# A change to a kernel

A Trainium2 kernel in Tile for eight cores. Each change is traced through the code before it is run; then its result is given, and at the end why.

## The inputs

From the reference program:

~~~python
D_MODEL = 2048
BATCH = 1
SEQ = 256
DEPTH = 1
CHUNK = 64
N_MEM = 256
POOL_WINDOWS = (2, 4, 8, 16)
POOL_GROUPS = len(POOL_WINDOWS)
POOL_WIDTH = D_MODEL
POOL_GROUP_DIM = POOL_WIDTH // POOL_GROUPS
SSD_EXPAND = 2
SSD_INNER = SSD_EXPAND * D_MODEL
SSD_HEAD_DIM = 64
SSD_HEADS = SSD_INNER // SSD_HEAD_DIM
SSD_GROUPS = 8
SSD_STATE = 128
SSD_CONV = 4
SSD_CONV_DIM = SSD_INNER + 2 * SSD_GROUPS * SSD_STATE
N_BRANCH = 2
IN_COLS = POOL_WIDTH + SSD_INNER + SSD_CONV_DIM + SSD_HEADS + N_BRANCH * D_MODEL
X_HEADS = 4
X_HEAD_DIM = 128
X_WIDTH = X_HEADS * X_HEAD_DIM
D_FF = 5632
EPS = 1e-6
kernel_name = "hybrid_pool_ssd_macaron_sandwich_block"
~~~

The reference program's inputs, by name, type and shape, before any split over the cores:

~~~text
x: bfloat16 [1, 256, 2048]
mem: bfloat16 [1, 256, 2048]
ffn1_pre_g: bfloat16 [1, 2048]
ffn1_w1: bfloat16 [1, 2048, 5632]
ffn1_w3: bfloat16 [1, 2048, 5632]
ffn1_w2: bfloat16 [1, 5632, 2048]
ffn1_post_g: bfloat16 [1, 2048]
mix_pre_g: bfloat16 [1, 2048]
w_in: bfloat16 [1, 2048, 16448]
b_gate: bfloat16 [1, 4096]
pool_w: bfloat16 [1, 4, 512, 512]
pool_scale: bfloat16 [1, 2048]
w_pool_out: bfloat16 [1, 2048, 2048]
conv_w: bfloat16 [1, 4, 6144]
conv_b: bfloat16 [1, 6144]
dt_bias: bfloat16 [1, 64]
a_log: bfloat16 [1, 64]
d_skip: bfloat16 [1, 64]
ssd_norm_g: bfloat16 [1, 4096]
w_ssd_out: bfloat16 [1, 4096, 2048]
w_mix_out: bfloat16 [1, 2048, 2048]
mix_post_g: bfloat16 [1, 2048]
xattn_pre_g: bfloat16 [1, 2048]
mem_norm_g: bfloat16 [1, 2048]
w_q: bfloat16 [1, 2048, 512]
w_k: bfloat16 [1, 2048, 512]
w_v: bfloat16 [1, 2048, 512]
w_xo: bfloat16 [1, 512, 2048]
xattn_post_g: bfloat16 [1, 2048]
ffn2_pre_g: bfloat16 [1, 2048]
ffn2_w1: bfloat16 [1, 2048, 5632]
ffn2_w3: bfloat16 [1, 2048, 5632]
ffn2_w2: bfloat16 [1, 5632, 2048]
ffn2_post_g: bfloat16 [1, 2048]
~~~

## The kernel

This version passes the check below. Parts that the changes do not touch are left out, as marked.

~~~python
import numpy as np
import ml_dtypes
import concourse.bass as bass
from concourse import mybir
BF = mybir.dt.bfloat16
F32 = mybir.dt.float32
H = mybir.dt.float16
I32 = mybir.dt.int32
ALU = mybir.AluOpType
ACT = mybir.ActivationFunctionType
AX = mybir.AxisListType
GROUPS = [list(range(8))]
ALL = ("core_a", "core_b", "hbm")
EPS = 1e-6
D = 2048
# ... lines 16 to 21 left out
def input_shard_spec():
    return {
# ... lines 24 to 27 left out
        "ffn2_w1": (None, None, ALL),
        "ffn2_w3": (None, None, ALL),
        "ffn2_w2": (None, ALL, None),
        "pool_w": (None, ("core_a", "core_b"), "hbm", None),
# ... lines 32 to 42 left out
def _consts():
    i = np.arange(128)
    ident = np.eye(128)
    upper = (i[:, None] <= i[None, :]).astype(np.float32)
    strict = (i[:, None] > i[None, :]).astype(np.float32)
    ones = np.ones((128, 128))
    sel = (i[:, None] % 16 == np.arange(16)[None, :]).astype(np.float32)
    c = np.concatenate([ident, upper, strict, ones, ones / D, ones / 512.0, sel], axis=1)
    return c.astype(np.float16)
def _pool_table():
    t = np.arange(256)
    out = np.zeros((8, 128, 3, 128), np.float32)
    for pid in range(8):
        w = (2, 4, 8, 16)[pid // 2]
        lo = np.maximum(t + 1 - w, 0)
        cnt = (t + 1 - lo).astype(np.float32)
        s = np.arange(256)
        m = ((s[:, None] <= t[None, :]) & (s[:, None] >= lo[None, :])) / cnt[None, :]
        m = m - np.eye(256)
# ... lines 62 to 64 left out
    return out.reshape(8 * 128, 3 * 128).astype(np.float16)
def kernel(tc, ins, outs):
    with tc.sbuf_pool(name="sb", bufs=1) as sb, tc.psum_pool(name="pp", bufs=8) as pp:
        Kernel(tc, ins, outs, sb, pp).build()
class Order:
    def __init__(self):
        self.now, self.tasks, self.events, self.pending = 0.0, [], {}, []
    def add(self, rank, gen):
        self.tasks.append([rank, gen, self.now, None])
    def fire(self, name, delay):
        self.pending.append((name, delay))
    def run(self):
        while self.tasks:
            def usable(t):
                return max(t[2], self.events.get(t[3], 1e9) if t[3] else 0.0)
            ready = [t for t in self.tasks if usable(t) <= self.now]
            if not ready:
                self.now = min(usable(t) for t in self.tasks)
                assert self.now < 1e8, [t[3] for t in self.tasks]
# ... lines 84 to 93 left out
                r = (0.0, 0.0)
            self.now += r[0]
            t[2] = self.now + r[1]
            for n, d in self.pending:
                self.events[n] = self.now + d
            self.pending = []
class Kernel:
# ... lines 101 to 107 stand in the diff
        full = 512 if dtype == F32 else 1024
        t = self.pp.tile([128, full], dtype, name=name, tag="ps")
        v = t[0:shape[0], 0:n]
        if len(shape) == 3:
            v = v.rearrange("p (a b) -> p a b", a=shape[1])
        return v
    def big(self, name, dtype=H):
        return self.sb.tile([128, 2048], dtype, name=name, tag="big4", bufs=BIG)
    def wt(self, name):
        return self.sb.tile([128, 8320], BF, name=name, tag="wt", bufs=NWT)
    def t2k(self, name, dtype=F32):
        n = 512 if dtype == F32 else 1024
        return self.sb.tile([128, n], dtype, name=name, tag="t2k", bufs=5)
    def t1k(self, name, dtype=H):
        n = 256 if dtype == F32 else 512
        return self.sb.tile([128, n], dtype, name=name, tag="t1k", bufs=7)
    def mm(self, out, lhsT, rhs, start, stop, after=None):
        r = self.nc.tensor.matmul(out, lhsT, rhs, start=start, stop=stop, skip_group_check=True)
        if after is not None:
            self.tc.add_manual_dep(
# ... lines 128 to 153 stand in the diff
            for o, i in pairs:
                n += cc.remote_dma_broadcast_einops(o, i, remote_sem=r, repeat=repeat, rearrange=rearrange, sizes=sizes)
            cc.wait_inc(r, n, acquire=[o for o, _ in pairs])
    def setup(self):
        nc, sb, ins = self.nc, self.sb, self.ins
        pg = nc.gpsimd.partition_id()
        ctab = nc.inline_tensor(_consts(), name="ctab")
# ... lines 161 to 167 left out
        self.identB = sb.tile([128, 128], BF, name="identB")
        nc.vector.tensor_copy(self.identB[:], self.ident)
        self.selB = sb.tile([128, 16], BF, name="selB")
        nc.vector.tensor_copy(self.selB[:], self.sel)
        self.onesDB = sb.tile([128, 128], BF, name="onesDB")
        nc.vector.tensor_copy(self.onesDB[:], self.onesD)
        self.ones512B = sb.tile([128, 128], BF, name="ones512B")
        nc.vector.tensor_copy(self.ones512B[:], self.ones512)
        self.gT = sb.tile([128, 8, 16], F32, name="gT")
        names = ["ffn1_pre_g", "ffn1_post_g", "mix_pre_g", "mix_post_g", "xattn_pre_g", "xattn_post_g", "ffn2_pre_g", "ffn2_post_g"]
        self.g = {nme: self.gT[:, v, :] for v, nme in enumerate(names)}
        row0 = sb.tile([16, 128], BF, name="row0", tag="t256", bufs=3)
        nc.scalar.dma_start(row0[:], ins[names[0]][0, :].rearrange("(k p) -> k p", p=128))
        p0 = self.ps([128, 16], BF, "gps0")
        nc.tensor.transpose(p0, row0[:], self.identB[0:16, 0:16])
        nc.vector.tensor_copy(self.gT[:, 0, :], p0)
        rows = sb.tile([128, 128], BF, name="rows", tag="t256", bufs=3)
        for v, nme in enumerate(names):
            if v:
                nc.gpsimd.dma_start(rows[(v - 1) * 16:v * 16, :], ins[nme][0, :].rearrange("(k p) -> k p", p=128))
        rows2 = sb.tile([128, 128], BF, name="rows2", tag="t256", bufs=3)
        nc.gpsimd.memset(rows2[:], 0.0)
        memg = sb.tile([128, 16], BF, name="memg")
        nc.gpsimd.dma_start(memg[:], ins["mem_norm_g"][0, :].rearrange("(p k) -> p k", p=128))
        self.memg = sb.tile([128, 16], F32, name="memgf")
        cw = ins["conv_w"][0]
# ... lines 194 to 198 left out
        nc.gpsimd.dma_start(rows2[40:44, :], ins["ssd_norm_g"][0, :].rearrange("(k p) -> k p", p=128))
        nc.gpsimd.dma_start(rows2[44:48, :], ins["pool_scale"][0, :].rearrange("(k p) -> k p", p=128))
        bt = sb.tile([64, 128], BF, name="biasR")
        nc.gpsimd.memset(bt[:], 0.0)
        cb, bg = ins["conv_b"], ins["b_gate"]
        for r, src in ((0, cb[:, bass.ds(pg * 512, 512)]), (4, cb[:, bass.ds(4096 + pg * 128, 128)]),
# ... lines 205 to 207 left out
            nc.gpsimd.dma_start(bt[r:r + v.shape[0], :], v)
        hv = sb.tile([128, 3, 8], BF, name="hv")
        for i, nme in enumerate(("dt_bias", "a_log", "d_skip")):
            nc.gpsimd.dma_start(hv[:, i, :], ins[nme][0, :].partition_broadcast(128))
        self.Mp = sb.tile([128, 3, 128], H, name="Mp")
        nc.gpsimd.dma_start(self.Mp[:].rearrange("p a b -> p (a b)"), ptab[bass.ds(pg * 128, 128), :])
        xo = sb.tile([32, 2048], BF, name="xo", tag="big4", bufs=BIG)
        for h in range(2):
            nc.gpsimd.dma_start(xo[h * 16:(h + 1) * 16, :], ins["x"][0, bass.ds(h * 128 + pg * 16, 16), :])
        self.memgb = memg
        self.pre = rows, rows2, bt, hv, xo
    def setup2(self):
        nc, sb = self.nc, self.sb
        rows, rows2, bt, hv, xo = self.pre
        p1 = self.ps([128, 112], BF, "gps")
# ... lines 223 to 225 left out
        p2 = self.ps([128, 128], BF, "gps2")
# ... lines 227 to 231 left out
        for nme in ("ffn1_post_g", "ffn2_post_g"):
            nc.vector.tensor_scalar(self.g[nme], self.g[nme], 0.5, None, ALU.mult)
        nc.vector.tensor_scalar(bt[0:32, :], bt[0:32, :], 0.5, None, ALU.mult)
# ... lines 235 to 238 left out
        nc.vector.tensor_scalar(self.negA[:], self.negA[:], -1.0, None, ALU.mult)
        self.hD = sb.tile([128, 8], F32, name="hD")
        nc.vector.tensor_scalar(self.hD[:], hv[:, 2, :], 1.0, None, ALU.mult)
        self.diag = sb.tile([128, 24, 128], BF, name="diag")
        for j in range(4):
            for i in range(6):
                col = 16 + j * 4 + i if i < 4 else (32 + j if i == 4 else 36 + j)
                nc.vector.tensor_scalar(self.diag[:, j * 6 + i, :], self.identB[:], self.vT[:, col:col + 1], 0.5, ALU.mult, ALU.mult)
        p3 = self.ps([128, 16, 32], BF, "xops")
# ... lines 248 to 250 left out
        for h in range(2):
            t = sb.tile([128, 16, 16], F32, name=f"hT{h}")
            nc.vector.tensor_copy(t[:], p3[:, :, h * 16:(h + 1) * 16])
            self.hT.append(t)
    def row_stats(self, src, name):
        xt = src
        sq = self.big(name + "sq", BF)
        ss = self.sb.tile([128, 2], F32, name=name + "ss", tag="ss2", bufs=3)
        self.nc.scalar.activation(sq[:], xt, ACT.Square, accum_out=ss[:, 0:1])
        return ss
    def row_scale(self, src, ss, name):
        self.rsqrt(ss[:, 1:2], ss[:, 0:1], 1.0 / D)
        xn = self.big(name + "n")
        self.nc.vector.tensor_scalar(xn[:], src, ss[:, 1:2], None, ALU.mult)
        return xn
    def row_flip(self, xn, dst, gain, name, cs=range(4), strided=False):
        nc = self.nc
        for c in cs:
            p = self.ps([128, 4, 128], H, name + "T")
            for k in range(4):
                kk = c * 4 + k
                nc.tensor.transpose(p[:, k, :], xn[:].rearrange("t (p k) -> t k p", k=16)[:, kk, :] if strided
                                    else xn[:, kk * 128:(kk + 1) * 128], self.ident)
            if c % 2 == 0:
                nc.vector.tensor_tensor(dst[:, c * 4:c * 4 + 4, :], p, self.bc(gain[:, c * 4:c * 4 + 4], 2, 128), ALU.mult)
            else:
                for k in range(4):
                    kk = c * 4 + k
                    nc.scalar.activation(dst[:, kk, :], p[:, k, :], ACT.Copy, scale=gain[:, kk:kk + 1])
    def load_w13(self, w1, w3, gs=(0, 1, 2)):
        if 0 in gs:
            self.wgs.append([])
        for g in gs:
            if g == 2:
                continue
            t = self.wt(f"wg{g}")[:, 0:8192].rearrange("p (k n) -> p k n", k=16)
            for k in range(0, 16, 4):
                for i, w in enumerate((w1, w3)):
                    self.load(t[:, k:k + 4, i * 256:(i + 1) * 256],
                              w[0, k * 128:(k + 4) * 128, g * 256:(g + 1) * 256].rearrange("(k p) n -> p k n", p=128))
            self.wgs[-1].append(t)
        if 2 not in gs:
            return
        t = self.wt("wg2")[:, 0:6144].rearrange("p (k n) -> p k n", k=16)
        for k in (slice(0, 8), slice(8, 16)):
            r1, r3 = (w[0].rearrange("(k p) n -> p k n", p=128)[:, k, :] for w in (w1, w3))
            self.load(t[:, k, 0:192], r1[:, :, 512:704])
            self.load(t[:, k, 192:384], r3[:, :, 512:704])
        self.wgs[-1].append(t)
    def load_w2(self, w2):
        ts = [self.wt(f"w2{i}")[:, 0:6144].rearrange("p (k n) -> p k n", k=3) for i in range(2)]
        for k in range(5):
            self.load(ts[k // 3][:, k % 3, :], w2[0, k * 128:(k + 1) * 128, :])
        self.load(ts[1][0:64, 2, :], w2[0, 640:704, :])
        self.w2s.append([ts[k // 3][:, k % 3, :] if k < 5 else ts[1][0:64, 2, :] for k in range(6)])
# ... lines 306 to 308 left out
    def gate_pair(self, a, b, hid):
        nc = self.nc
        shape = list(a.shape)
        n = int(np.prod(shape[1:]))
        th = self.t1k("th", F32)[0:shape[0], 0:n]
        if len(shape) == 3:
            th = th.rearrange("p (a b) -> p a b", a=shape[1])
        nc.scalar.activation(th, a, ACT.Tanh, scale=0.5)
        nc.vector.scalar_tensor_tensor(th, th, 1.0, a, ALU.add, ALU.mult)
        nc.vector.scalar_tensor_tensor(hid, th, 0.5, b, ALU.mult, ALU.mult)
    def tail_pair(self, a, hid4, hid5):
        nc = self.nc
        n = a[0].shape[1]
# ... lines 322 to 328 left out
    def up_both(self, xT, g):
        hid = self.hid1
        if g < 2:
            accs = [self.ps([128, 2, 256], name=f"acc{j}") for j in range(2)]
            first = [None, None]
            for k in range(KT):
                for j in range(2):
                    for i in range(2):
                        r = self.mm(accs[j][:, i, :], self.wcol(g, k, j, i), xT[:, k, :], start=(k == 0 and i == 0),
                                    stop=(k == KT - 1), after=first[j])
# ... lines 339 to 342 left out
        a = [self.ps([128, 256], name=f"acc{j}") for j in range(3)]
# ... lines 344 to 347 left out
    def ffn_up(self, h, u):
        hid = self.hid2[:, :, h * 128:(h + 1) * 128]
        for g in range(3):
            acc = self.ps([128, 4, 128], name="acc")
# ... lines 352 to 360 left out
    def down(self, h, lhs, ws, name, dtype=H, scale=1.0):
        f = self.big(name, dtype)
        n = len(ws)
        for cg in range(4):
            p = self.ps([128, 512], name=name + "ps")
            for k, w in enumerate(ws):
                q = w.shape[0]
                self.mm(p, lhs[0:q, k, :], w[:, cg * 512:(cg + 1) * 512], start=(k == 0), stop=(k == n - 1))
            if cg % 2 == 0:
                self.nc.vector.tensor_scalar(f[:, cg * 512:(cg + 1) * 512], p, scale, None, ALU.mult)
            else:
                self.nc.scalar.activation(f[:, cg * 512:(cg + 1) * 512], p, ACT.Copy, scale=scale)
# ... lines 373 to 379 stand in the diff
    def ush(u, k):
        return u[:].rearrange("p (r k t) -> p r k t", r=8, k=16)[:, :, k, :]
    def reduce_tokens(self, h, dtype=H):
        rv = self.rv[h]
        sel = self.sel if dtype == H else self.selB[:]
        p = self.ps([128, 16, 16], name="fT")
        for k in range(KT):
            self.mm(p[:, k, :], rv[:, k * 128:(k + 1) * 128], sel, start=True, stop=True)
        return p
    def meansq(self, sq):
        p = self.ps([128, 16], name="ssq")
        for k in range(KT):
            self.mm(p, self.onesDB[:], sq[:, k, :], start=(k == 0), stop=(k == KT - 1))
        return p
    def rsqrt(self, out, in_, scale=1.0):
        v = self.nc.vector
        n = int(np.prod(out.shape[1:]))
        x = self.sb.tile([128, 128], F32, name="nx", tag="nx", bufs=1)[0:out.shape[0], 0:n]
        q = self.sb.tile([128, 128], F32, name="nq", tag="nq", bufs=1)[0:out.shape[0], 0:n]
        v.tensor_scalar(x, in_, scale, EPS, ALU.mult, ALU.add)
        v.tensor_scalar(out.bitcast(I32), x.bitcast(I32), -0.5, 1597463007.0, ALU.mult, ALU.add)
        for _ in range(2):
            v.tensor_tensor(q, out, out, ALU.mult)
            v.scalar_tensor_tensor(q, q, -0.5, x, ALU.mult, ALU.mult)
            v.scalar_tensor_tensor(out, q, 1.5, out, ALU.add, ALU.mult)
    def rstd(self, p, eps, n=16):
        r = self.sb.tile([128, 16], F32, name="rstd", tag="rstd", bufs=4)
        self.rsqrt(r[:, 0:n], p)
        return r
    def bnd_tile(self, name, dtype=F32):
        return self.sb.tile([128, 16, 16], dtype, name=name, tag="bf" if dtype == F32 else "bb", bufs=3)
    def post_norm(self, p, h, gpost):
        nc = self.nc
        sq = self.bnd_tile("sq", BF)
        nc.scalar.activation(sq[:], p, ACT.Square)
        fg = self.bnd_tile("fg")
        nc.vector.tensor_tensor(fg[:], p, self.bc(gpost, 2, 16), ALU.mult)
        yield 0.42, 1.0
        r = self.rstd(self.meansq(sq), EPS)
        nc.vector.tensor_tensor(fg[:], fg[:], self.bc(r[:], 1, 16), ALU.mult)
        nc.vector.tensor_tensor(self.hT[h][:], self.hT[h][:], fg[:], ALU.add)
    def pre_norm(self, h, gpre, dtype=H):
        nc = self.nc
        sq = self.bnd_tile("sq2", BF)
        nc.scalar.activation(sq[:], self.hT[h][:], ACT.Square)
        hg = self.bnd_tile("hg")
        nc.vector.tensor_tensor(hg[:], self.hT[h][:], self.bc(gpre, 2, 16), ALU.mult)
        yield 0.42, 3.6
        r = self.rstd(self.meansq(sq), EPS)
        u = self.bnd_tile("u", dtype)
        nc.vector.tensor_tensor(u[:], hg[:], self.bc(r[:], 1, 16), ALU.mult)
# ... lines 431 to 437 stand in the diff
        yield f"rs{h}"
        p = self.reduce_tokens(h)
        yield from self.post_norm(p, h, self.g["ffn1_post_g"])
        yield from self.pre_norm(h, self.g["mix_pre_g"])
        self.gather_u(h)
        yield 0.42, 0.0
    def load_kv(self, part):
        ins = self.ins
        if part == 0:
            t = self.wt("kvw")
            self.memr = t[:, 4096:6144]
# ... lines 449 to 454 stand in the diff
        self.mt = self.big("memT")
        ss = self.row_stats(self.memr, "mem")
        self.memn = self.row_scale(self.memr, ss, "mem")
    def memory_kv(self, part):
        nc, sb = self.nc, self.sb
        mv = self.mt[:].rearrange("p (k t) -> p k t", k=16)
        for c in () if part else range(2):
            self.row_flip(self.memn, mv, self.memg, "mem", (2 * c, 2 * c + 1), True)
            yield 0.55, 0.0
        if not part:
            return
        kv = sb.tile([128, 2, 128], H, name="kv")
        for i in range(2):
            wv = self.wkv[i]
            p = self.ps([128, 128], name="kvps")
            for k in range(KT):
                if i == 0:
                    self.mm(p, wv[:, k, :], mv[:, k, :], start=(k == 0), stop=(k == KT - 1))
                else:
                    self.mm(p, mv[:, k, :], wv[:, k, :], start=(k == 0), stop=(k == KT - 1))
            nc.vector.tensor_copy(kv[:, i, :], p)
# ... lines 476 to 516 stand in the diff
            self.load(self.wmix[k], ins["w_mix_out"][0, k * 128:(k + 1) * 128, :])
    def silu(self, acc, dst, n, half):
        nc = self.nc
        th = self.t2k("th2")[:, 0:n * 128].rearrange("p (a b) -> p a b", a=n)
        nc.scalar.activation(th, acc, ACT.Tanh, scale=half)
        nc.vector.scalar_tensor_tensor(dst, th, 1.0, acc, ALU.add, ALU.mult)
    def cols(self, name, h, n, w, o, bias=None):
        u = self.us[h]
        p = self.ps([128, n, 128], name=name)
        self.acc[name] = p
        for i in range(n):
            if bias is not None:
                self.bias_mm(p[:, i, :], bias + i)
            for k in range(KT):
                self.mm(p[:, i, :], w[:, k, o + i * 128:o + (i + 1) * 128], self.ush(u, k),
                        start=(bias is None and k == 0), stop=(k == KT - 1))
            if i < n - 1:
                yield 1.06, 0.0
    def proj(self, h):
        nc, sb, st, order = self.nc, self.sb, self.st[h], self.order
        u = self.us[h]
        xb = sb.tile([128, 6, 131], H, name=f"xb{h}", tag="xb", bufs=2)
        if h == 0:
            nc.gpsimd.memset(xb[:, :, 0:3], 0.0)
# ... lines 541 to 546 stand in the diff
        nc.vector.tensor_copy(uc[:].rearrange("p (k r t) -> p r k t", k=16, r=8),
                              u[:].rearrange("p (r k t) -> p r k t", r=8, k=16))
        order.fire(f"bc{h}", 0.6)
        yield 1.06, 0.0
        p = self.ps([128, 264], name="pdt")
        for k in range(KT):
            self.mm(p, uc[:, k * 128:(k + 1) * 128], self.wbc[:, k, 256:520], start=(k == 0), stop=(k == KT - 1))
        pN = sb.tile([128, 256], H, name=f"pN{h}", tag="pN", bufs=2)
        dt = sb.tile([128, 4, 8], F32, name=f"dt{h}", tag="dt", bufs=2)
        nc.vector.tensor_tensor(dt[:, 0, :], p[:, 256:264], self.dtb, ALU.add)
# ... lines 557 to 559 left out
        nc.vector.scalar_tensor_tensor(dt[:, 0, :], dt[:, 0, :], 0.0, dt[:, 1, :], ALU.max, ALU.add)
        nc.vector.tensor_tensor(dt[:, 2, :], dt[:, 0, :], self.negA[:], ALU.mult)
        nc.scalar.copy(pN[:], p[:, 0:256])
        ua = self.t2k("ua", H)
        uav = ua[:].rearrange("p (a b) -> p a b", a=8)
        for r in range(8):
            nc.vector.tensor_scalar(uav[:, r, :], self.U, dt[:, 2, r:r + 1], None, ALU.mult)
        ab = sb.tile([128, 8], H, name="ab", tag="ab", bufs=2)
        nc.vector.tensor_copy(ab[:], dt[:, 2, :])
# ... lines 569 to 579 stand in the diff
        st["zs"] = zs
        order.fire(f"z{h}", 1.5)
        yield 1.06, 0.0
    def proj_gates(self, h):
        yield from self.cols("gt", h, 4, self.wga, 0, bias=32)
        tg = self.t2k("tg")
        self.nc.scalar.activation(tg[:], self.acc["gt"].rearrange("p a b -> p (a b)"), ACT.Tanh, scale=0.5)
        self.st[h]["tg"] = tg
        self.order.fire(f"g{h}", 1.0)
        yield 1.06, 0.0
    def pool(self, h):
        nc, st = self.nc, self.st
        yield f"dt{h}"
        p = self.ps([128, 2, 128], name="poolps")
# ... lines 594 to 601 left out
        nc.scalar.copy(pT[:], p)
        yield 0.2, 0.6
        q = self.ps([128, 4, 128], name="mixps")
        for j in range(4):
            for i in range(2):
                self.mm(q[:, j, :], self.pw[:, i, j * 128:(j + 1) * 128], pT[:, i, :], start=(i == 0), stop=(i == 1))
        mx = self.t1k("mx")
        mxv = mx[:].rearrange("p (a b) -> p a b", a=4)
# ... lines 610 to 616 stand in the diff
    def ssd(self, h):
        nc, sb, st = self.nc, self.sb, self.st
        s = st[h]
        sT = sb.tile([128, 6, 128], H, name=f"sT{h}", tag="sT", bufs=2)
        s["sT"] = sT
        s["w"] = []
        def conv(i0, n):
            cv = self.ps([128, n, 128], name="cv")
# ... lines 625 to 630 left out
        def decay(srcs, cb, name):
            e = self.t2k(name, H)
            ev = e[:].rearrange("p (a b) -> p a b", a=8)
            for b in range(2):
                p = self.ps([128, 4, 128], name=name + "ps")
# ... lines 636 to 638 left out
            nc.vector.tensor_tensor(ev, ev, self.bc(cb, 1, 8), ALU.mult)
            return ev
        yield f"bc{h}"
        conv(4, 2)
        yield 0.66, 1.2
        p = self.ps([128, 128], name="cb")
        self.mm(p, sT[:, 4, :], sT[:, 5, :], start=True, stop=True)
        cbm = sb.tile([128, 128], H, name="cbm", tag="t256", bufs=3)
        nc.vector.tensor_tensor(cbm[:], p, self.mask, ALU.mult)
        if h == 1:
            p = self.ps([128, 128], name="cb2")
# ... lines 650 to 655 left out
        s["w"].append((h, decay(lambda b: [(self.Mst, uav[:, b * 4:(b + 1) * 4, :])], cbm[:], "ed")))
        yield 0.53, 0.0
        if h == 1:
            a0 = st[0]["ab"]
            s["w"].append((0, decay(lambda b: [(self.Mst, self.bc(a0[:, b * 4:(b + 1) * 4], 2, 128)),
                                               (self.ones, uav[:, b * 4:(b + 1) * 4, :])], cb2[:], "eo")))
            yield 1.06, 0.0
        yield f"xs{h}"
        conv(0, 4)
        yield 1.3, 1.7
        xp = self.ps([128, 512], H, name="xN")
# ... lines 667 to 670 left out
        nc.vector.tensor_tensor(X[:].rearrange("p (a b) -> p a b", a=8), xv, self.bc(dt[:, 0, :], 2, 64), ALU.mult)
        xD = self.t1k("xD")
        nc.vector.tensor_tensor(xD[:].rearrange("p (a b) -> p a b", a=8), xv, self.bc(self.hD[:], 2, 64), ALU.mult)
        s["X"] = X
        yield 0.27, 1.6
        y = self.ps([128, 4, 128], name="yT")
        first = None
        for i in range(4):
            r = self.mm(y[:, i, :], xD[:, i * 128:(i + 1) * 128], self.ident, start=(i == 0), stop=False, after=first)
            first = first or r
        for n, (src, wv) in enumerate(s["w"]):
            X = st[src]["X"]
            for r in range(8):
                o = (r % 2) * 64
                self.mm(y[o:o + 64, r // 2, :], X[:, r * 64:(r + 1) * 64], wv[:, r, :], start=False,
                        stop=(n == len(s["w"]) - 1), after=first)
# ... lines 687 to 689 left out
        nc.vector.scalar_tensor_tensor(yg[:], y.rearrange("p a b -> p (a b)"), 0.5, s["zs"][:], ALU.mult, ALU.mult)
        sq = self.t1k("ysq", BF)
        nc.scalar.activation(sq[:], yg[:], ACT.Square)
        yield 0.0, 1.4
        p = self.ps([128, 128], name="yss")
        for i in range(4):
            self.mm(p, self.ones512B[:], sq[:, i * 128:(i + 1) * 128], start=(i == 0), stop=(i == 3))
        rs = sb.tile([128, 128], F32, name="yrs", tag="yrs", bufs=1)
        self.rsqrt(rs[:], p)
        yn = self.t1k("yn")
        for i in range(4):
            c = slice(i * 128, (i + 1) * 128)
            nc.vector.scalar_tensor_tensor(yn[:, c], yg[:, c], self.ng[:, i:i + 1], rs[:], ALU.mult, ALU.mult)
# ... lines 703 to 715 stand in the diff
            nc.vector.tensor_tensor(v[:, :, 0, :], v[:, :, 0, :], v[:, :, 1, :], ALU.add)
        yield 0.0, 1.3
        ya = self.ps([128, 2, 128], name="ya")
        for c in range(2):
            cc = slice(c * 128, (c + 1) * 128)
            for k in range(KT):
                g, i = k // 4, k % 4
                rv = s["rp"][i // 2][:].rearrange("p (r k t) -> p r k t", r=8, k=2)[:, 2 * g, i % 2, :]
                self.mm(ya[:, c, :], self.wp[:, k, cc], rv, start=(k == 0), stop=(k == KT - 1))
# ... lines 725 to 727 left out
        nc.vector.scalar_tensor_tensor(ma[:], s["tg"][:, 0:256], 1.0, ya.rearrange("p a b -> p (a b)"), ALU.add, ALU.mult)
        yield f"ry{h}"
        yb = self.ps([128, 2, 128], name="yb")
        m = sb.tile([128, 2, 128], H, name="m", tag="m", bufs=1)
        mb = self.t1k("mb", F32)
        for c in range(2):
            cc = slice(c * 128, (c + 1) * 128)
            n = 0
            for i in range(4):
                for r in range(8):
                    rv = s["ry"][i // 2][:].rearrange("p (r k t) -> p r k t", r=8, k=2)[:, r, i % 2, :]
                    self.mm(yb[:, c, :], self.ws[:, r * 4 + i, cc], rv, start=(n == 0), stop=(n == 31))
                    n += 1
            nc.vector.scalar_tensor_tensor(mb[:, cc], s["tg"][:, 256 + c * 128:384 + c * 128], 1.0, yb[:, c, :], ALU.add, ALU.mult)
            nc.vector.tensor_tensor(m[:, c, :], ma[:, cc], mb[:, cc], ALU.add)
            yield 2.12, (0.7 if c else 0.0)
        yield from self.down(h, m, self.wmix, f"mp{h}", scale=0.5)
    def load_xattn(self):
# ... lines 746 to 753 stand in the diff
            self.load(self.wxo[hd], ins["w_xo"][0, hd * 128:(hd + 1) * 128, :])
    def chain2(self, h):
        nc, sb = self.nc, self.sb
        yield f"m{h}"
        yield f"rs{h}"
        p = self.reduce_tokens(h)
# ... lines 760 to 765 stand in the diff
            for k in range(KT):
                self.mm(p[:, hd, :], self.wq[:, k, hd * 128:(hd + 1) * 128], u[:, k, :], start=(k == 0), stop=(k == KT - 1))
        qT = sb.tile([128, 4, 32], H, name="qT", tag="qT", bufs=1)
        nc.vector.memset(qT[:], 0.0)
        nc.vector.tensor_copy(qT[:, :, 0:16], p)
        yield 1.7, 0.5
        sc = self.ps([128, 256], name="sc")
        for hd in range(4):
            self.mm(sc[hd * 32:(hd + 1) * 32, :].rearrange("p (a m) -> p a m", a=2), qT[:, hd, :],
                    self.kva[:, 2 * hd:2 * hd + 2, 0, :], start=True, stop=True)
        st = sb.tile([128, 4], F32, name="sst", tag="sst", bufs=2)
        scale = 1.0 / float(np.sqrt(128.0))
        nc.vector.reduce_max(st[:, 0:1], sc, axis=AX.X)
        nc.vector.tensor_scalar(st[:, 1:2], st[:, 0:1], -scale, None, ALU.mult)
        ex = self.t1k("ex", F32)
        nc.scalar.activation(ex[:], sc, ACT.Exp, bias=st[:, 1:2], scale=scale, accum_out=st[:, 2:3])
        nc.vector.reciprocal(st[:, 3:4], st[:, 2:3])
        pr = sb.tile([128, 256], H, name="pr", tag="pr", bufs=1)
        nc.vector.tensor_scalar(pr[:], ex[:], st[:, 3:4], None, ALU.mult)
        yield 0.2, 2.0
        tp = self.ps([128, 2, 128], H, name="prT")
# ... lines 787 to 791 left out
        op = self.ps([128, 4, 16], name="ops")
        for hd in range(4):
            for a in range(2):
                self.mm(op[:, hd, :], self.kva[:, 2 * hd + a, 1, :], pT[:, a, hd * 32:hd * 32 + 16], start=(a == 0), stop=(a == 1))
# ... lines 796 to 798 left out
        ap = self.ps([128, 16, 16], name="ap")
# ... lines 800 to 804 left out
        yield from self.pre_norm(h, self.g["ffn2_pre_g"], BF)
        self.gather_u(h, BF)
        self.order.fire(f"v{h}", 2.6 + AGLAT)
        yield 0.42, 0.0
    def chain3(self, h):
        nc, sb = self.nc, self.sb
        yield f"f{h}"
        yield f"rs{h}"
        p = self.reduce_tokens(h, BF)
        yield from self.post_norm(p, h, self.g["ffn2_post_g"])
        yield 0.42, 2.6
        hb = self.bnd_tile("hb", BF)
        nc.vector.tensor_copy(hb[:], self.hT[h][:])
        o = sb.tile([16, 2048], BF, name="orow", tag="big4", bufs=BIG)
        for c in range(2):
            p = self.ps([16, 8, 128], BF, name="op")
            for k in range(8):
                nc.tensor.transpose(p[:, k, :], hb[:, c * 8 + k, :], self.identB[:])
            if c == 0:
                nc.vector.tensor_copy(o[:, 0:1024], p.rearrange("p a b -> p (a b)"))
# ... lines 825 to 831 stand in the diff
        E = mybir.EngineType
        self.st, self.us, self.u, self.rv, self.acc = [{}, {}], [None] * 2, [None] * 2, [None] * 2, {}
        self.order = Order()
        with self.tc.manual_schedule(engines={E.PE, E.Activation, E.DVE}):
            self.order.add(9, self.main())
            for h in range(2):
                self.order.add(h, self.chain1(h))
                self.order.add(2 + 2 * h, self.ssd(h))
                self.order.add(3 + 2 * h, self.pool(h))
                self.order.add(6 + h, self.mixer_tail(h))
# ... lines 842 to 847 stand in the diff
        yield 0.0, 0.0
    def main(self):
        ins = self.ins
        xs = self.wt("xs")
        xTt = xs[:, 0:4096].bitcast(H).rearrange("p (k t) -> p k t", k=16)
# ... lines 853 to 903 stand in the diff
~~~

## The check

Each version is built for the chip and then run in the instruction-level simulator with its race detector on. The run must end, and the outputs must be finite and agree with the reference within bounds. A version can fail by a data race, a semaphore race, a deadlock, NaN or inf, wrong values, a read of memory that it has not written, or a refusal by the build. The simulator fills memory that was never written with NaN and refuses most reads of bytes that still belong to an earlier tile. Tile gives a tile its slot at its first write; tiles of one tag take their slots in the order in which the code first writes them, while other ready work may be reordered; a deadlock over slots is found when the kernel is built. The race detector takes semaphore waits and drains, with what follows from them, as order. Queue order serves between TensorE's matmuls and transposes, except in the row-tile case below; on another engine it does not order a compute instruction's write after an earlier compute instruction's read, whatever the distance. It also counts as data races, when nothing orders them, two engines on one PSUM bank and 32-partition quadrant, reads included; two matmuls from different row tiles of one tiling mode into one bank and quadrant; and two Pool instructions in which different Q7 cores both read or both write the same 16 partitions, the cores being counted from each operand's start partition. A wait on an engine's compute instruction covers its earlier compute instructions. Most reads of SBUF or PSUM bytes last written under another tensor's name are refused, padding included.

## Change 1, to the kernel above

~~~diff
--- before.py
+++ after.py
@@ -101,7 +101,8 @@
     def __init__(self, tc, ins, outs, sb, pp):
         self.tc, self.nc, self.sb, self.pp = tc, tc.nc, sb, pp
         self.ins, self.outs = ins, outs
-        self.loads = []
+        self.loads, self.defer, self.pace, self.lastpe = [], None, False, None
+        self.todo, self.windows, self.dma = [], [], 0.0
         self.wgs, self.w2s = [], []
     def ps(self, shape, dtype=F32, name="ps"):
         n = int(np.prod(shape[1:]))
@@ -128,26 +129,59 @@
                 r.ins, after.ins.name,
                 mybir.DependencyInfo(mybir.DependencyClass.NoSync, mybir.DependencyReason.DATA),
                 reason="bank start first")
+        self.lastpe = r
         return r
     def bias_mm(self, out, row):
         self.mm(out, self.biasR[:], self.ident[0:64, row:row + 1].to_broadcast([64, 128]), start=True, stop=False)
-    def load(self, out, in_, depth=4):
+    def load(self, out, in_, depth=3):
+        if self.defer is not None:
+            self.defer.append((out, in_))
+            return
         d = self.nc.sync.dma_start(out, in_)
+        dep = mybir.DependencyInfo(mybir.DependencyClass.Sync, mybir.DependencyReason.DATA)
         if len(self.loads) >= depth:
-            self.tc.add_manual_dep(
-                d.ins, self.loads[-depth].ins.name,
-                mybir.DependencyInfo(mybir.DependencyClass.Sync, mybir.DependencyReason.DATA),
-                reason="bounded load backlog")
+            self.tc.add_manual_dep(d.ins, self.loads[-depth].ins.name, dep, reason="bounded load backlog")
+        if self.pace and self.lastpe is not None:
+            self.tc.add_manual_dep(d.ins, self.lastpe.ins.name, dep, reason="load paced by PE")
         self.loads.append(d)
-        return d
+    def queue(self, name, after, fn, *args):
+        self.defer = []
+        fn(*args)
+        self.todo.append((name, after, self.defer))
+        self.defer = None
+    def loader(self):
+        o = self.order
+        for name, after, items in self.todo:
+            if after:
+                yield after
+            for out, in_ in items:
+                while True:
+                    hold = [b for a, b in self.windows if a <= o.now < b]
+                    if hold:
+                        yield 0.0, max(hold) - o.now + 0.01
+                    elif self.dma - o.now > 2.4:
+                        yield 0.0, self.dma - o.now - 2.3
+                    else:
+                        break
+                row = out.shape[-1] * 2 * (16 if name == "kv" else 1)
+                n = int(np.prod(out.shape)) * 2 // row
+                self.dma = max(self.dma, o.now + 1.7) + n * (7.0 if row < 64 else max(22.75, row * 0.0475)) / 16e3
+                self.load(out, in_)
+                yield 0.0, 0.0
+            o.fire(f"ld_{name}", self.dma - o.now + 1.0)
+            yield 0.0, 0.0
     @staticmethod
     def bc(ap, axis, n):
         u = ap.unsqueeze(axis)
         shape = list(u.shape)
         shape[axis] = n
         return u.to_broadcast(shape)
-    def send(self, pairs, stream, repeat=None, rearrange=None, sizes=None):
+    def send(self, pairs, stream, repeat=None, rearrange=None, sizes=None, at=1.0):
         tc = self.tc
+        t = self.order.now + at
+        size = 1.5 * len(pairs)
+        self.windows.append((t - 1.2, t + size - 1.2))
+        self.dma = max(self.dma, t + 0.3) + size
         with tc.collective(replica_groups=GROUPS, shared_outs=[o for o, _ in pairs], sems=1, stream=stream) as cc:
             (r,) = cc.sems
             n = 0
@@ -373,7 +407,7 @@
             if cg < 3:
                 yield n * 0.27, 0.0
         self.rv[h] = rv = self.big(f"rv{h}", dtype)
-        self.send([(rv[:], f[:])], f"s{h}", rearrange="R (S t) f -> S (R t) f", sizes={"t": 16})
+        self.send([(rv[:], f[:])], f"s{h}", rearrange="R (S t) f -> S (R t) f", sizes={"t": 16}, at=n * 0.27 + 0.8)
         self.order.fire(f"rs{h}", RSLAT)
         yield n * 0.27, 0.0
     @staticmethod
@@ -431,7 +465,7 @@
         self.u[h] = u
     def gather_u(self, h, dtype=H):
         ua = self.big(f"ua{h}", dtype)
-        self.send([(ua[:].rearrange("p (r k t) -> p r k t", r=8, k=16), self.u[h][:])], f"s{h}", repeat="R p k t -> S p R k t")
+        self.send([(ua[:].rearrange("p (r k t) -> p r k t", r=8, k=16), self.u[h][:])], f"s{h}", repeat="R p k t -> S p R k t", at=3.0)
         self.us[h] = ua
         self.order.fire(f"u{h}", 2.6 + AGLAT)
     def chain1(self, h):
@@ -449,6 +483,8 @@
             self.load(self.memr, ins["mem"][0])
             self.wkv = [t[:, i * 2048:(i + 1) * 2048].rearrange("p (k n) -> p k n", k=16) for i in range(2)]
             return
+        self.pw = self.sb.tile([128, 2, 512], BF, name="pw")
+        self.load(self.pw[:], ins["pool_w"][0, 0].rearrange("(k p) n -> p k n", p=128))
         for i, nme in enumerate(("w_k", "w_v")):
             self.load(self.wkv[i], ins[nme][0].rearrange("(p k) n -> p k n", p=128))
     def memory_norm(self):
@@ -476,41 +512,43 @@
             if i == 0:
                 yield 1.06, 0.0
         self.kva = sb.tile([128, 8, 2, 128], H, name="kva")
-        self.send([(self.kva[:], kv[:])], "kv", repeat="R p a m -> S p R a m")
+        self.send([(self.kva[:], kv[:])], "kv", repeat="R p a m -> S p R a m", at=1.5)
         yield 1.06, 0.0
-    def load_win(self):
-        ps = self.nc.sync.partition_id()
+    def load_win(self, name):
+        ps = self.psync
         rows = self.ins["w_in"][0].rearrange("(k p) n -> p k n", p=128)
         def view(t, n):
             return t[:, 0:16 * n].rearrange("p (k n) -> p k n", k=16)
         def part(t, o, base, n, step):
             for k in range(0, 16, step):
                 self.load(t[:, k:k + step, o:o + n], rows[:, k:k + step, bass.ds(base + ps * n, n)])
-        self.wbc = view(self.wt("wbc"), 520)
-        part(self.wbc, 0, 10240, 128, 16)
-        part(self.wbc, 128, 11264, 128, 16)
-        self.wxs = view(self.wt("wxs"), 512)
-        part(self.wxs, 0, 6144, 512, 4)
-        part(self.wbc, 256, 0, 256, 8)
-        part(self.wbc, 512, 12288, 8, 16)
-        self.wz = view(self.wt("wz"), 512)
-        part(self.wz, 0, 2048, 512, 4)
-        self.wga = view(self.wt("wga"), 512)
-        part(self.wga, 0, 12352, 256, 8)
-        part(self.wga, 256, 14400, 256, 8)
+        if name == "bc":
+            self.wbc = view(self.wt("wbc"), 520)
+            part(self.wbc, 0, 10240, 128, 4)
+            part(self.wbc, 128, 11264, 128, 4)
+            part(self.wbc, 256, 0, 256, 4)
+            part(self.wbc, 512, 12288, 8, 16)
+        elif name == "xs":
+            self.wxs = view(self.wt("wxs"), 512)
+            part(self.wxs, 0, 6144, 512, 2)
+        elif name == "z":
+            self.wz = view(self.wt("wz"), 512)
+            part(self.wz, 0, 2048, 512, 2)
+        else:
+            self.wga = view(self.wt("wga"), 512)
+            part(self.wga, 0, 12352, 256, 4)
+            part(self.wga, 256, 14400, 256, 4)
     def load_mix(self):
         sb, ins = self.sb, self.ins
-        self.pw = sb.tile([128, 2, 512], BF, name="pw")
-        self.load(self.pw[:], ins["pool_w"][0, 0].rearrange("(k p) n -> p k n", p=128))
         m1, m2 = self.wt("m1"), self.wt("m2")
         wp = m1[:, 0:4096].rearrange("p (k n) -> p k n", k=16)
         ws = m2[:, 0:8192].rearrange("p (k n) -> p k n", k=32)
         vp = ins["w_pool_out"][0].rearrange("(k p) n -> p k n", p=128)
         vs = ins["w_ssd_out"][0].rearrange("(k p) n -> p k n", p=128)
-        for k in range(0, 16, 8):
-            self.load(wp[:, k:k + 8, :], vp[:, k:k + 8, :])
-        for k in range(0, 32, 8):
-            self.load(ws[:, k:k + 8, :], vs[:, k:k + 8, :])
+        for k in range(0, 16, 4):
+            self.load(wp[:, k:k + 4, :], vp[:, k:k + 4, :])
+        for k in range(0, 32, 4):
+            self.load(ws[:, k:k + 4, :], vs[:, k:k + 4, :])
         self.wp, self.ws = wp, ws
         self.wmix = [m1[:, 4096 + k * 2048:4096 + (k + 1) * 2048] for k in range(2)]
         for k in range(2):
@@ -541,6 +579,7 @@
         else:
             nc.scalar.copy(xb[:, :, 0:3], self.st[0]["xb"][:, :, 128:131])
         st["xb"] = xb
+        yield "ld_bc"
         yield from self.cols("bc", h, 2, self.wbc, 0)
         nc.scalar.copy(xb[:, 4:6, 3:131], self.acc["bc"])
         uc = self.big(f"uc{h}")
@@ -569,11 +608,13 @@
         st["pN"], st["dt"], st["uav"], st["ab"] = pN, dt, uav, ab
         order.fire(f"dt{h}", 5.0)
         yield 2.2, 0.0
+        yield "ld_xs"
         yield from self.cols("xs", h, 4, self.wxs, 0)
         nc.scalar.copy(xb[:, 0:2, 3:131], self.acc["xs"][:, 0:2, :])
         nc.vector.tensor_copy(xb[:, 2:4, 3:131], self.acc["xs"][:, 2:4, :])
         order.fire(f"xs{h}", 0.7)
         yield 1.06, 0.0
+        yield "ld_z"
         yield from self.cols("z", h, 4, self.wz, 0)
         zs = self.t1k("zs")
         self.silu(self.acc["z"], zs[:].rearrange("p (a b) -> p a b", a=4), 4, 0.5)
@@ -610,7 +651,7 @@
         nc.vector.tensor_tensor(mxv, q, self.bc(self.pscale, 2, 128), ALU.mult)
         rp = [self.big(f"rp{h}{i}") for i in range(2)]
         self.send([(rp[i][:].rearrange("p (r k t) -> p r k t", r=8, k=2), mxv[:, 2 * i:2 * i + 2, :]) for i in range(2)],
-                  f"s{h}", repeat="R p k t -> S p R k t")
+                  f"s{h}", repeat="R p k t -> S p R k t", at=1.3)
         st[h]["rp"] = rp
         self.order.fire(f"rp{h}", 0.9 + AG2LAT)
         yield 0.53, 0.0
@@ -703,13 +744,14 @@
         ynv = yn[:].rearrange("p (a b) -> p a b", a=4)
         rs_ = [self.big(f"ry{h}{i}") for i in range(2)]
         self.send([(rs_[i][:].rearrange("p (r k t) -> p r k t", r=8, k=2), ynv[:, 2 * i:2 * i + 2, :]) for i in range(2)],
-                  f"s{h}", repeat="R p k t -> S p R k t")
+                  f"s{h}", repeat="R p k t -> S p R k t", at=3.6)
         s["ry"] = rs_
         self.order.fire(f"ry{h}", 3.3 + AG2LAT)
         yield 0.27, 0.0
     def mix_out(self, h):
         nc, sb, st = self.nc, self.sb, self.st
         s = st[h]
+        yield "ld_mix"
         yield f"rp{h}"
         for i in range(2):
             v = s["rp"][i][:].rearrange("p (g r x) -> p g r x", g=4, r=2)
@@ -746,8 +788,8 @@
         ins = self.ins
         self.wq = self.wt("wq")[:, 0:8192].rearrange("p (k n) -> p k n", k=16)
         v = ins["w_q"][0].rearrange("(k p) n -> p k n", p=128)
-        for c in range(0, 16, 4):
-            self.load(self.wq[:, c:c + 4, :], v[:, c:c + 4, :])
+        for c in range(0, 16, 2):
+            self.load(self.wq[:, c:c + 2, :], v[:, c:c + 2, :])
         t = self.wt("wxo")
         self.wxo = [t[:, hd * 2048:(hd + 1) * 2048] for hd in range(4)]
         for hd in range(4):
@@ -760,6 +802,7 @@
         yield from self.post_norm(p, h, self.g["mix_post_g"])
         yield from self.pre_norm(h, self.g["xattn_pre_g"])
         yield 0.42, 2.7
+        yield "ld_xa"
         u = self.u[h]
         p = self.ps([128, 4, 16], name="qps")
         for hd in range(4):
@@ -825,7 +868,7 @@
             else:
                 nc.scalar.copy(o[:, 1024:2048], p.rearrange("p a b -> p (a b)"))
         oa = self.big(f"oa{h}", BF)
-        self.send([(oa[:], o[:])], f"s{h}", repeat="R t f -> S (R t) f")
+        self.send([(oa[:], o[:])], f"s{h}", repeat="R t f -> S (R t) f", at=2.0)
         nc.sync.dma_start(self.outs[0][0, h * 128:(h + 1) * 128, :], oa[:])
         yield 1.0, 0.0
     def build(self):
@@ -842,6 +885,7 @@
                 self.order.add(h, self.chain2(h))
                 self.order.add(h, self.chain3(h))
             self.order.run()
+        print("order", self.order.now, {k: round(v, 1) for k, v in self.order.events.items()})
     def mixer_tail(self, h):
         yield from self.mix_out(h)
         self.order.fire(f"m{h}", 0.0)
@@ -853,51 +897,83 @@
         xr = [xs[:, 4096 + h * 2048:4096 + (h + 1) * 2048] for h in range(2)]
         for h in range(2):
             self.nc.sync.dma_start(xr[h], ins["x"][0, h * 128:(h + 1) * 128, :])
+        self.psync = self.nc.sync.partition_id()
         warm = self.big("warm", BF)
         self.nc.vector.memset(warm[:, 0:512], 0.0)
         wp = self.ps([128, 512], name="warmps")
-        for _ in range(24):
+        for _ in range(14):
             self.mm(wp, warm[:, 0:128], warm[:, 0:512], start=True, stop=True)
         self.setup()
         g = self.g
-        ss = [self.row_stats(xr[h], f"x{h}") for h in range(2)]
+        nc = self.nc
+        ss = self.sb.tile([128, 6], F32, name="xss")
+        sq = self.big("xsq", BF)
+        nc.scalar.activation(sq[:], xr[0], ACT.Square, accum_out=ss[:, 0:1])
+        sq2 = self.big("xsq2", BF)
+        nc.vector.scalar_tensor_tensor(sq2[:, 0:1024], xr[1][:, 0:1024], 1.0, xr[1][:, 0:1024], ALU.mult, ALU.mult,
+                                       accum_out=ss[:, 1:2])
+        nc.scalar.activation(sq2[:, 1024:2048], xr[1][:, 1024:2048], ACT.Square, accum_out=ss[:, 2:3])
+        nc.vector.tensor_tensor(ss[:, 1:2], ss[:, 1:2], ss[:, 2:3], ALU.add)
+        self.rsqrt(ss[:, 4:6], ss[:, 0:2], 1.0 / D)
         xn = []
         for h in range(2):
-            xn.append(self.row_scale(xr[h], ss[h], f"x{h}"))
-        for h in range(2):
-            self.row_flip(xn[h], xTt[:, :, h * 128:(h + 1) * 128], g["ffn1_pre_g"], f"x{h}")
+            xn.append(self.big(f"xn{h}"))
+            nc.vector.tensor_scalar(xn[h][:], xr[h], ss[:, 4 + h:5 + h], None, ALU.mult)
+        for c in range(4):
+            for h in range(2):
+                self.row_flip(xn[h], xTt[:, :, h * 128:(h + 1) * 128], g["ffn1_pre_g"], f"x{h}", (c,))
         self.load_w13(ins["ffn1_w1"], ins["ffn1_w3"])
         self.load_kv(0)
         self.load_w2(ins["ffn1_w2"])
-        self.load_kv(1)
-        self.load_win()
-        self.load_mix()
-        self.load_w13(ins["ffn2_w1"], ins["ffn2_w3"], (0,))
-        self.load_xattn()
+        self.queue("kv", None, self.load_kv, 1)
+        self.queue("bc", "up0", self.load_win, "bc")
+        self.queue("xs", "up1", self.load_win, "xs")
+        self.queue("z", "up2", self.load_win, "z")
+        self.queue("ga", "up2", self.load_win, "ga")
+        self.queue("mix", "dn1", self.load_mix)
+        self.queue("fa", "kvd", self.load_w13, ins["ffn2_w1"], ins["ffn2_w3"], (0,))
+        self.queue("xa", "xs1", self.load_xattn)
+        self.queue("fb", "z1", self.load_w13, ins["ffn2_w1"], ins["ffn2_w3"], (1,))
+        self.queue("fc", "g1", self.load_w13, ins["ffn2_w1"], ins["ffn2_w3"], (2,))
+        self.queue("w2", "m1", self.load_w2, ins["ffn2_w2"])
+        self.dma = 19.0
+        self.pace = True
+        self.order.add(-1, self.loader())
         self.hid1 = self.sb.tile([128, 6, 256], H, name="hid", tag="hid", bufs=1)
         self.wg = self.wgs[0]
         self.up_both(xTt, 0)
+        self.order.fire("up0", 0.0)
+        yield 8.4, 0.0
         self.up_both(xTt, 1)
+        self.order.fire("up1", 0.0)
+        yield 8.4, 0.0
         self.setup2()
         self.memory_norm()
         self.up_both(xTt, 2)
-        yield 25.0, 1.0
+        self.order.fire("up2", 0.0)
+        yield 6.3, 1.5
         self.w2 = self.w2s[0]
         for h in range(2):
             yield from self.down(h, self.hid1[:, :, h * 128:(h + 1) * 128], self.w2, f"f{h}")
+            self.order.fire(f"dn{h}", 0.0)
+            if h:
+                yield "ld_kv"
             yield from self.memory_kv(h)
-        self.load_w13(ins["ffn2_w1"], ins["ffn2_w3"], (1, 2))
-        self.load_w2(ins["ffn2_w2"])
+        self.order.fire("kvd", 0.0)
+        yield 0.0, 0.0
         for h in range(2):
             yield f"u{h}"
             yield from self.proj(h)
+            yield "ld_ga"
             yield from self.proj_gates(h)
         self.wg, self.w2 = self.wgs[1], self.w2s[1]
         self.hid2 = self.sb.tile([128, 6, 256], BF, name="hid2", tag="hid", bufs=1)
         for h in range(2):
             yield f"v{h}"
+            yield "ld_fc"
             yield from self.ffn_up(h, self.us[h])
             yield 0.0, 1.0
+            yield "ld_w2"
             yield from self.down(h, self.hid2[:, :, h * 128:(h + 1) * 128], self.w2, f"f{h}", BF)
             self.order.fire(f"f{h}", 0.0)
             yield 0.0, 0.0
~~~

### Trace

**Step 1. Hunks in the diff's order.**
- `__init__`: new state `defer`, `pace`, `lastpe`, `todo`, `windows`, `dma`.
- `mm`: records `lastpe`. `load`: depth 4 to 3, deferral, and a Sync dependency on `lastpe` when `pace` is set. `queue` and `loader` are new.
- `send`: `at`, which feeds only `windows` and `dma`. Callers pass values.
- `load_kv(1)`: allocates and loads `pw`, which leaves `load_mix`.
- `load_win(name)`: split in four, finer chunks, `psync`. `load_mix` and `load_xattn`: finer chunks.
- `proj`, `mix_out`, `chain2`: new waits `ld_*`. `build`: a print.
- `main`: 14 warm matmuls, new statistics in `xss`, reordered flips, queued loads, events `up*`, `dn*`, `kvd`.

**Step 2. Deferred loads: can a reader be traced before its load?** `queue` calls the function with `self.defer = []`, so tiles and views such as `self.wbc` exist at once, while the DMAs are created only in `loader`. A consumer emitted earlier would read unwritten bytes. Consumers one by one:
- `wbc`: `yield "ld_bc"` stands before `cols("bc")` and `pdt`.
- `wxs`, `wz`: `ld_xs` and `ld_z`.
- `wga`: `yield "ld_ga"` before `proj_gates`.
- `wp`, `ws`, `wmix`: `yield "ld_mix"` opens `mix_out`.
- `wq`, `wxo`: `ld_xa` before `qps`; the `wxo` use follows.
- `wgs[1]`: three parts, fa, fb, fc. `ffn_up` waits only on `ld_fc`, but `todo` is served in order, so fa and fb precede it.
- `w2s[1]`: `ld_w2` before the second `down`.
- `wkv`: `memory_kv(0)` uses `memn` and `mt`, not `wkv`; for h = 1 `if h: yield "ld_kv"` precedes it.
- `pw`: `pool` waits only on `dt{h}`. That event is fired in `proj` after `ld_bc`, and kv precedes bc in `todo`. Written first.

**Step 3. Are the lists intact?** `load_w13(..., (0,))` appends a new list; (1,) and (2,) append to `wgs[-1]`, still index 1. The first call with the default gs made index 0. `load_w2` gives `w2s[0]` directly and `w2s[1]` queued. Correct.

**Step 4. Can the Order stall?** The loader waits for up0, up1, up2, up2, dn1, kvd, xs1, z1, g1, m1. Main fires up0 to up2, then dn1 before its own `ld_kv`; kv has no `after`, so `ld_kv` does not need dn1. kvd follows. proj(1) needs bc, xs, z and ga, whose gates are up0 to up2, but ga precedes mix, and mix needs only dn1. xa needs xs1, which needs `ld_xs` only. fc needs g1, fired in `proj_gates(1)`. w2 needs m1, which needs `ld_mix`, rp1, g1 and ry1, none from the FFN2 part. `ld_xa` is needed by chain2, and xa waits on kvd and xs1. No circle. The delays in the inner loop are positive: `max(hold) - o.now + 0.01`, and dma - now - 2.3 > 0.1.

**Step 5. Does the `wt` tag deadlock?** First writes before: xs, wg0, wg1, wg2, kvw, w20, w21, wbc, wxs, wz, wga, m1, m2, wg0, wq, wxo, wg1, wg2, two w2. Now the loader gives bc, xs, z, ga, mix, fa, xa, fb, fc, w2: the same sequence. NWT is left out. With seven slots the first seven fill; wbc takes what `up_both(0)` frees (gate up0), wxs wg1's (up1), wz and wga those of wg2 and xs (up2), m1/m2 w2's (dn1), wg0 kvw's (kvd), wq/wxo wbc's and wxs's (xs1), then z1, g1 and m1. Each gate comes after the emission of the last reads of those slots. With more slots it is easier.

**Step 6. Does pacing add a cycle?** `add_manual_dep(d.ins, self.lastpe.ins.name, dep, ...)` makes the DMA wait for an already emitted matmul. By step 2 that matmul reads only loads emitted earlier, so the edge points backwards. The backlog edge `self.loads[-depth]` is backwards too. In the slot map of step 5 no earlier matmul needs a slot that d itself must free. No cycle.

**Step 7. Other tags under the shifted emission.** `bb` has three buffers. chain2(0) may park u0 at `ld_xa`, and chain2(1) may park u1; the third serves sq and sq2 in turn, each released by its `meansq`. No block. `t2k` has five: tg0, tg1, ed1, eo and one of ua1/th2 make five, with ua1 dead after the eo decay; ed0 is read at y0, which at rank 2 is emitted some 6 µs after xs0, while main still has z0, the gates and the bc columns before ua1. Fits. `big4` depends on BIG and `t1k` partly on left-out lines; the startup count of big tiles is unchanged (xsq, xsq2, xn0, xn1 for two sq and two n).

**Step 8. The new statistics.** ACT squares `xr[0]` into ss[:,0:1]. VectorE computes `scalar_tensor_tensor(... 1.0 ..., ALU.mult, ALU.mult, accum_out=ss[:, 1:2])` over columns 0:1024, ACT the rest into 2:3. The sum goes in place to 1:2, then `self.rsqrt(ss[:, 4:6], ss[:, 0:2], 1.0 / D)`: shapes [128,2] on both sides, all inputs written; column 3 is neither written nor read. Both tensor inputs are the same SBUF view, so the Trainium skill's two-quadrant hang on VectorE does not arise. The accumulator output is fp32. Does the accumulator add rather than multiply? The Trainium skill speaks of ops that also write out an accumulator, but does not say which reduction this op uses; a sum is the plain reading. This stays a residual doubt. Column overlaps between ACT and VectorE are tracked by Tile, which orders the add after both.

**Step 9. Flip and normalisation.** `xn[h]` = xr × ss[:,4+h]; each (c, h) writes `xTt[:, c*4:c*4+4, h*128:...]`, all eight covered. `up_both` reads it afterwards. The xs tile stays alive until `up_both(2)`.

**Step 10. Chunk arithmetic.** wbc: o = 0, 128, 256, 512 with widths 128, 128, 256, 8 fill 520. wz at step 2: k = 0, 2, ..., 14. ws: step 4 to 32. wq: `range(0, 16, 2)`. `pw` has the shape and source it had. `psync` is made on `nc.sync` before `load_win` uses it. All full.

**Step 11. PSUM and races.** `up_both` is now separated by yields, with no new PSUM writer. The 14 matmuls of `warmps` write with start and have no reader. `send` keeps its pairs and streams; `at` does not reach the collective. The engine of each consumer is unchanged, and Tile waits on the load DMA itself, so an early model event costs only time.

**Step 12. Weighing.** No certain fault is found. The riskiest new access is the deferred weight read, for instance `pw` in `pool`, closed by `yield "ld_bc"` behind the sequential `todo`. What remains is the VectorE accumulator's meaning (wrong values or a refusal) and a slot deadlock in `big4` or `t1k` under the new emission order. The forecast is a pass.

Verdict before the run: it passes the check (chance of passing: 75 in 100).

### Result

The version passed the check.

## Why change 1 passed

A near version read memory that it had not written, or went out of bounds:

~~~text
concourse.bass_interp.WorkerFailure: Worker process crashed during simulation: 1 (exit code 1), 2 (exit code 1), 3 (exit code 1), 4 (exit code 1), 5 (exit code 1), 6 (exit code 1), 7 (exit code 1), 8 (exit code 1)
Worker 1 raised RuntimeError: Attempt to read data for sbuf tensor pw_299 (id: 42) accessed memory that's uninitialized
(The other workers' errors are in this exception's `raised`, and on stderr.)
~~~

From that version to this one:

~~~diff
--- before.py
+++ after.py
@@ -164,7 +164,7 @@
                     else:
                         break
-                row = out.shape[-1] * 2
+                row = out.shape[-1] * 2 * (16 if name == "kv" else 1)
                 n = int(np.prod(out.shape)) * 2 // row
-                self.dma = max(self.dma, o.now + 1.7) + n * max(22.75, row * 0.0475) / 16e3
+                self.dma = max(self.dma, o.now + 1.7) + n * (7.0 if row < 64 else max(22.75, row * 0.0475)) / 16e3
                 self.load(out, in_)
                 yield 0.0, 0.0
@@ -181,5 +181,5 @@
         t = self.order.now + at
         size = 1.5 * len(pairs)
-        self.windows.append((self.order.now, t + size - 0.5))
+        self.windows.append((t - 1.2, t + size - 1.2))
         self.dma = max(self.dma, t + 0.3) + size
         with tc.collective(replica_groups=GROUPS, shared_outs=[o for o, _ in pairs], sems=1, stream=stream) as cc:
@@ -484,4 +484,6 @@
             self.wkv = [t[:, i * 2048:(i + 1) * 2048].rearrange("p (k n) -> p k n", k=16) for i in range(2)]
             return
+        self.pw = self.sb.tile([128, 2, 512], BF, name="pw")
+        self.load(self.pw[:], ins["pool_w"][0, 0].rearrange("(k p) n -> p k n", p=128))
         for i, nme in enumerate(("w_k", "w_v")):
             self.load(self.wkv[i], ins[nme][0].rearrange("(p k) n -> p k n", p=128))
@@ -539,6 +541,4 @@
     def load_mix(self):
         sb, ins = self.sb, self.ins
-        self.pw = sb.tile([128, 2, 512], BF, name="pw")
-        self.load(self.pw[:], ins["pool_w"][0, 0].rearrange("(k p) n -> p k n", p=128))
         m1, m2 = self.wt("m1"), self.wt("m2")
         wp = m1[:, 0:4096].rearrange("p (k n) -> p k n", k=16)
~~~

Most easily broken was `pw`. `pool` waits for `yield f"dt{h}"` and later feeds `self.pw[:, i, j * 128:(j + 1) * 128]` to the mixps matmuls; it has no `ld_` wait of its own. In the near version `load_mix` made and loaded `pw`. That load was queued as `mix`, behind `dn1` and after kv, bc, xs, z and ga. Of the loader's events only `ld_kv` and `ld_bc` must come before `dt0`, so nothing put the DMA in the program before the read. The message names `pw_299` as uninitialized; likely the reader was a mixps matmul of `pool(0)`.

Here `load_kv(1)` loads `pw` first. The `kv` entry has no `after` and heads `todo`, which `loader` serves in order; `order.fire(f"dt{h}", 5.0)` stands after `yield "ld_bc"`. So the DMA is emitted before any read of `pw`, and Tile makes the read wait for it.

The rule comes from the message and the code: Tile orders a read only after a write already traced. Before the change, `main` called `load_mix` undeferred, ahead of `proj`. The hunks that move `pw` decide; their effect without the near version's other differences was not run.

On a chip. No chip run of this version is shown, and a pass in the simulator leaves that open.

The trace in hindsight. Step 2 decided it: it named `pw`, saw that `pool` "waits only on `dt{h}`", and closed this with `ld_bc` and the place of kv before bc; step 12 ranked it riskiest. One statement in step 4 is false, without harm: `xs1` does not need "`ld_xs` only", because `main` reaches `proj(1)` only after `proj(0)` and `proj_gates(0)`, which also wait for `ld_bc`, `ld_z` and `ld_ga`; all of these precede xa in `todo`, so there is still no circle. Step 5 assumed seven slots, as NWT is not printed; step 7 judged `t2k` by an estimated "some 6 µs" and left `big4` and `t1k` to unseen lines. The pass settles those slot doubts for this build, and in the simulator the step 8 doubt about whether `accum_out` sums.

To carry over. When loads move from straight-line code into a deferred queue, check for each reader, including one that waits only on another task's event, that this event cannot fire before the queue has emitted the load.
